# A change to a kernel

A Trainium2 kernel in raw Bass. Each change is traced through the code before it is run; then its result is given, and at the end why.

## The inputs

From the reference program:

~~~python
D_MODEL = 1024
BATCH = 1
SEQ = 1024
DEPTH = 2
DEC_BATCH = 8
DEC_SEQ = 1
PAST_LEN = 8192
PAGE_SIZE = 128
N_EVEN = (DEPTH + 1) // 2
N_ODD = DEPTH // 2
S5_WIDTH = D_MODEL // 2
S5_GROUP = 16
S5_GROUPS = S5_WIDTH // S5_GROUP
S5_STATE = 64
MLA_HEADS = 16
MLA_NOPE = 64
MLA_ROPE = 32
MLA_V = 64
MLA_Q_LORA = 384
MLA_KV_LORA = 256
MLA_THETA = 10000.0
MLA_SCALE = 1.0 / math.sqrt(MLA_NOPE + MLA_ROPE)
SWA_HEADS = 16
SWA_KV_HEADS = 4
SWA_HD = 64
SWA_GQ = SWA_HEADS // SWA_KV_HEADS
WINDOW = 128
ROT_DIM = SWA_HD // 4
ROPE_THETA = 500000.0
SWA_SCALE = 1.0 / math.sqrt(SWA_HD)
D_FF = 2816
CONV_W = 3
EPS = 1e-6
NEG = -1e30
Q_BLOCK = 128
EVEN_IN = S5_WIDTH + MLA_Q_LORA + MLA_KV_LORA + MLA_ROPE
EVEN_MIX = S5_WIDTH + MLA_HEADS * MLA_V
ODD_IN = (SWA_HEADS + 2 * SWA_KV_HEADS) * SWA_HD
ODD_MIX = SWA_HEADS * SWA_HD
kernel_name = 'hybrid_s5_mla_swa_convffn_step'
~~~

The reference program's inputs, by name, type and shape:

~~~text
x_prompt: float32 [1, 1024, 1024]
x_sample: float32 [8, 1, 1024]
page_table: int32 [8, 64]
state_s5_re: float32 [1, 8, 32, 64]
state_s5_im: float32 [1, 8, 32, 64]
cache_mla_ckv: float32 [1, 640, 128, 256]
cache_mla_krope: float32 [1, 640, 128, 32]
cache_swa_k: float32 [1, 8, 128, 4, 64]
cache_swa_v: float32 [1, 8, 128, 4, 64]
state_ffn_conv: float32 [2, 8, 2, 2816]
norm_mix: float32 [2, 1024]
norm_ffn: float32 [2, 1024]
final_norm: float32 [1024]
e_w_in: float32 [1, 1024, 1184]
e_s5_lam_re: float32 [1, 32, 64]
e_s5_lam_im: float32 [1, 32, 64]
e_s5_log_dt: float32 [1, 32]
e_s5_b_re: float32 [1, 32, 64, 16]
e_s5_b_im: float32 [1, 32, 64, 16]
e_s5_c_re: float32 [1, 32, 16, 64]
e_s5_c_im: float32 [1, 32, 16, 64]
e_s5_d: float32 [1, 512]
e_s5_w_glu: float32 [1, 512, 512]
e_s5_b_glu: float32 [1, 512]
e_q_norm: float32 [1, 384]
e_w_uq: float32 [1, 384, 16, 96]
e_kv_norm: float32 [1, 256]
e_w_uk: float32 [1, 256, 16, 64]
e_w_uv: float32 [1, 256, 16, 64]
e_w_out: float32 [1, 1536, 1024]
o_w_in: float32 [1, 1024, 1536]
o_sinks: float32 [1, 16]
o_w_out: float32 [1, 1024, 1024]
f_w_gate: float32 [2, 1024, 2816]
f_w_up: float32 [2, 1024, 2816]
f_conv_w: float32 [2, 3, 2816]
f_conv_b: float32 [2, 2816]
f_w_down: float32 [2, 2816, 1024]
~~~

## The kernel

This version passes the check below. Parts that the changes do not touch are left out, as marked.

~~~python
import math
from contextlib import ExitStack
import numpy as np
import concourse.bass as bass
from concourse import mybir
F32 = mybir.dt.float32
F32R = mybir.dt.float32r
I32 = mybir.dt.int32
ALU = mybir.AluOpType
ACT = mybir.ActivationFunctionType
AX = mybir.AxisListType.X
P = 128
D = 1024
KD = D // P
T = 1024
NS = 8
NT = T + NS
TT = NT // 3
# ... lines 19 to 47 left out
    def link(self, ins):
        self.mark(ins)
        self.settle()
# ... lines 51 to 56 left out
class Slabs:
    def __init__(self, nc, sb, sem, ones):
        self.nc, self.ones = nc, ones
        self.raw = sb("slab_raw", [P, 2, KD, P])
# ... lines 61 to 68 left out
        self.rows = 0
# ... lines 70 to 73 left out
    def load(self, sp, s, n, kc, src):
        sp.wait_ge(self.split_done[s], n + 1)
        sp.dma_start(self.raw[:, s, 0:kc, :], src).then_inc(self.raw_in[s], 16)
    def high(self, act, s, n, kc, rows):
        act.wait_ge(self.raw_in[s], (n + rows) * 16 + 16)
        act.wait_ge(self.mm_done[s], n + 1)
        self.nc.scalar.copy(self.hi[:, s, 0:kc, :], self.raw[:, s, 0:kc, :]).then_inc(self.hi_done[s], 1)
    def low(self, pool, s, n, kc):
        pool.wait_ge(self.hi_done[s], n + 1)
        self.nc.gpsimd.tensor_tensor(self.lo[:, s, 0:kc, :], self.raw[:, s, 0:kc, :],
                                     self.hi[:, s, 0:kc, :].bitcast(F32), ALU.subtract).then_inc(self.split_done[s], 1)
    def split(self, pool, s, n, kc):
        nc, raw = self.nc, self.raw[:, s, 0:kc, :]
        hi = self.hi[:, s, 0:kc, :]
        pool.wait_ge(self.raw_in[s], (n + self.rows) * 16 + 16)
        pool.wait_ge(self.mm_done[s], n + 1)
        one = self.ones[:, 0:1].unsqueeze(2).broadcast_to((P, kc, P))
        nc.gpsimd.tensor_tensor(hi, raw, one, ALU.mult).then_inc(self.hi_done[s], 1)
        pool.wait_ge(self.hi_done[s], n + 1)
        nc.gpsimd.tensor_tensor(self.lo[:, s, 0:kc, :], raw, hi.bitcast(F32),
                                ALU.subtract).then_inc(self.split_done[s], 1)
    def products(self, pe, s, n, kc, x_hi, x_lo, before=()):
# ... lines 96 to 98 left out
        for k in range(kc):
# ... lines 100 to 102 left out
            for t in range(3):
                cols = slice(t * TT, (t + 1) * TT)
                nc.tensor.matmul(out[:, t, 0:TT], a, x_hi(k)[:, cols], start=k == 0, stop=False)
                nc.tensor.matmul(out[:, t, 0:TT], b, x_hi(k)[:, cols], start=False, stop=False)
                last = nc.tensor.matmul(out[:, t, 0:TT], a, x_lo(k)[:, cols], start=False, stop=k == kc - 1)
        last.then_inc(self.mm_done[s], 1)
def build(nc, A, O):
    with ExitStack() as outer:
        def scope(ctx):
            def sb(name, shape, dt=F32):
                return ctx.enter_context(nc.sbuf_tensor("sb_" + name, shape, dt))
            def ps(name, shape, dt=F32):
                return ctx.enter_context(nc.psum_tensor("ps_" + name, shape, dt))
            return sb, ps
        def sem(name):
            return outer.enter_context(nc.semaphore(name))
        osb, _ = scope(outer)
        const_in = sem("const_in")
        ones = osb("ones", [P, P])
        slabs = Slabs(nc, osb, sem, ones)
# ... lines 123 to 130 left out
        def at(name, slot, shape, dt=F32, skip=0):
            return nc.alloc_sbuf_tensor_at("sb_" + name, shape, dt, offset=AT + slot * NT * 4 + skip)
# ... lines 133 to 136 left out
        V = nc.vector
# ... lines 138 to 140 left out
        with nc.Block() as block:
# ... lines 142 to 149 left out
            def _(dve):
                nc.vector.memset(ones[:, :], 1.0)
                nc.vector.memset(eps[:, :], EPS)
                for s in range(2):
                    dve.sem_inc(slabs.split_done[s], 1)
                    dve.sem_inc(slabs.mm_done[s], 1)
                    dve.sem_inc(slabs.free[s], 1)
# ... lines 157 to 168 left out
        def norm_dve(dve, i, m, x, gain, acc, sq):
            if gain is not None:
                dve.wait_ge(norm_hi, 8 * (i // 2) + m + 1)
                V.scalar_tensor_tensor(out=lo(m), in0=x, scalar=gain, in1=hi(m).bitcast(F32),
                                       op0=ALU.mult, op1=ALU.subtract).then_inc(norm_lo, 1)
# ... lines 174 to 178 left out
        def norm_sums(pe, i, acc, dst, t):
# ... lines 180 to 182 left out
            nc.tensor.matmul(dst(t), ones[:, :], acc[:, t * TT:(t + 1) * TT], start=True, stop=True).then_inc(norm_sum, 1)
# ... lines 184 to 218 left out
        with ExitStack() as ctx:
# ... lines 220 to 234 left out
            swap_lanes = [q ^ 16 for q in range(32)]
            thirds = [slice(t * TT, (t + 1) * TT) for t in range(3)]
            evacuated = lambda eng, q: eng.wait_ge(slabs.free[q % 2], n0 + q // 2 + 2)
            with nc.Block() as block:
# ... lines 239 to 263 left out
                def _(pe):
                    def lat_sums(i, a, *ts):
                        pe.wait_ge(lat_added, (2, 3)[i])
                        for t in ts:
                            if t == 2:
                                pe.wait_ge(lat_root, 3 * i + 1)
                            nc.tensor.matmul(tot(t), ones[:, :], a[:, thirds[t]], start=True, stop=True).then_inc(lat_sum, 1)
# ... lines 271 to 282 left out
                def _(act):
# ... lines 284 to 298 left out
                    nc.scalar.copy(v3(z[:, tile(0), :]), slabs.out[:, 0, :, 0:TT]).then_inc(slabs.free[0], 1)
# ... lines 300 to 314 left out
                def _(dve):
# ... lines 316 to 383 left out
                    dve.sem_inc(tab_done, 1)
# ... lines 385 to 390 left out
                    pr, pi = (lambda e: pw[:, 0, e, :]), (lambda e: pw[:, 1, e, :])
                    ar, ai = pr(1), pi(1)
# ... lines 393 to 396 left out
                    def power(e, a, b):
                        V.tensor_tensor(v1, pr(a), pr(b), ALU.mult)
                        V.tensor_tensor(v2, pi(a), pi(b), ALU.mult)
                        V.tensor_tensor(va, pr(a), pi(b), ALU.mult)
                        tt(am, pi(a), pr(b), ALU.mult)
                        tt(pr(e), v1, v2, ALU.subtract)
# ... lines 403 to 408 left out
                    ts(am, ar, 1.0, None, ALU.subtract)
                    tt(den, v1, v2, ALU.add)
                    ch.link(V.reciprocal(den, den))
                    for out, a, b, op in ((zr, am, ai, ALU.add), (zi, ai, am, ALU.subtract)):
# ... lines 413 to 422 left out
                    ch.link(V.stream_shuffle(kr_s[:, :], kr, swap_lanes))
# ... lines 424 to 430 left out
        outer.enter_context(mid)
        zsb, _ = scope(mid)
        mix5 = zsb("mix5", [P, 4, NT])
        mixa = zsb("mixa", [P, 8, NT])
        qs = zsb("mla_qs", [NOPE + ROPE, H, NS])
        sel = zsb("dec_sel", [P, H])
        wukT = z[0:NOPE, 0:4, :].rearrange("p a t -> p (a t)")[:, 0:H * KVL].rearrange("p (h c) -> p h c", h=H)
        wuv = slabs.raw.rearrange("p s k m -> p s (k m)")
        dec_w_in, pages_in = sem("dec_w_in"), sem("dec_pages_in")
# ... lines 440 to 447 stand in the diff
            for dst, src in ((wq, "w_uq"), (wkv, "w_ukv")):
                sp.dma_start(dst[:, :, :], A[src][bass.ds(gi, 1)].rearrange("a p k c -> p (a k) c")).then_inc(mla_in, 16)
        bg, glu_in = at("glu_b", 26, [P, 4], skip=3968), sem("glu_w_in")
        wg = slabs.raw.rearrange("p s k c -> p (s k c)").rearrange("p (m k c) -> p m k c", m=4, k=4)
        with ExitStack() as ctx:
            _, ps = scope(ctx)
# ... lines 454 to 462 left out
            last, sp_out = few("s5_last", [P, 2, NTILE5]), few("s5_pout", [P, 2, NTILE5])
# ... lines 464 to 466 left out
            tm = [slabs.raw.rearrange("p s k c -> p (s k c)"), g.rearrange("p r k c -> p (r k c)"),
# ... lines 468 to 475 left out
            rows4 = [slice(32 * k, 32 * k + 32) for k in range(4)]
            with nc.Block() as block:
# ... lines 478 to 488 left out
                def _(pe):
                    MM = nc.tensor.matmul
# ... lines 491 to 495 left out
                    for r in range(2):
                        for m in range(4):
                            for k in range(4):
                                mm = MM(bank[:, k, (r * 4 + m) * NS:(r * 4 + m + 1) * NS], bw[rows4[k], m, r, :],
                                        z[rows4[k], m, T:NT], start=True, stop=True)
                    mm.then_inc(bus_done, 1)
                    for l in range(1, LC):
                        b0 = (0, 6, 4, 6)[l]
# ... lines 504 to 508 left out
                        for r in range(2):
                            for m in range(4):
                                mm = nc.tensor.transpose(bank[:, b0 + r, m * P:(m + 1) * P],
# ... lines 512 to 529 left out
                    def local(q):
                        b0 = 4 + 2 * (q % 2)
# ... lines 532 to 542 left out
                    def carried(q):
                        b0 = 4 + 2 * (q % 2)
# ... lines 545 to 580 left out
                def _(act):
                    ch = Chain(act, act_chain, chain_at["act"])
                    act.wait_ge(bt_done, 1)
                    for r in range(2):
                        nc.scalar.copy(bpow[:, 0, r, :, :].rearrange("p a b -> p (a b)"), bank[:, 4 + r, :]).then_inc(bt_ev, 1)
                    for m in range(4):
                        nc.scalar.copy(u4[:, m, :, :], z[:, m, 0:T].rearrange("p (c j) -> p j c", j=LC)).then_inc(u_ready, 1)
                    for l in range(1, LC):
                        b0 = (0, 6, 4, 6)[l]
                        act.wait_ge(wst_done, l)
                        for r in range(2):
                            nc.scalar.copy(wst[:, l - 1, r, :, :].rearrange("p a b -> p (a b)"), bank[:, b0 + r, :]).then_inc(wst_ev, 1)
                    for q in range(4):
                        b0 = 4 + 2 * (q % 2)
# ... lines 595 to 603 left out
                def _(dve):
# ... lines 605 to 624 left out
                    pr, pi = (lambda e: pw[:, 0, e, :]), (lambda e: pw[:, 1, e, :])
# ... lines 626 to 639 left out
                    dve.sem_inc(bpow_done, 3)
# ... lines 641 to 649 left out
                    dve.sem_inc(cz_done, 1)
# ... lines 651 to 657 left out
                    V.tensor_tensor(ca[:, :, 1, :, :], ws(2, 4), ws(3, 4), ALU.subtract).then_inc(ca_done, 1)
# ... lines 659 to 669 left out
                    for q in range(4):
# ... lines 671 to 680 left out
                        first = ch.n
# ... lines 682 to 684 left out
                        upto(first)
# ... lines 686 to 688 left out
                        dve.sem_inc(s_read, 1)
                        ch.mark(V.tensor_tensor(w[2], w[2], w[3], ALU.subtract))
                        fourth = ch.n
                        for part, ready in ((0, third), (1, fourth)):
                            upto(ready)
                            for k in range(4):
                                m = V.tensor_tensor_scan(g[:, part, k, :], mag4[:, 4 * q + k:4 * q + k + 1].broadcast_to((P, NC5)),
# ... lines 696 to 706 left out
                        V.tensor_tensor(hh[:, q % 2, 0, :, 4:NC5 + 4], w[0], w[2], ALU.subtract)
                        upto(ch.n)
                        ch.link(V.tensor_tensor(hh[:, q % 2, 1, :, 4:NC5 + 4], w[1], w[3], ALU.add))
                        dve.sem_inc(h_done, 1)
                        V.tensor_copy(last[:, :, 4 * q:4 * q + 4], hh[:, q % 2, :, :, NC5 + 3])
# ... lines 712 to 714 left out
                    b8 = lambda v: v.unsqueeze(2).broadcast_to((P, NTILE5, NS))
                    for r, (zs, zo, a0, a1, op) in enumerate(((zr, zi, ar, ai, ALU.subtract), (zi, zr, ai, ar, ALU.add))):
# ... lines 717 to 724 left out
                    dve.sem_inc(hs_done, 1)
                    for r, (a0, a1, op) in enumerate(((zr, zi, ALU.subtract), (zi, zr, ALU.add))):
                        V.tensor_tensor(v1, last[:, 0, :], a0, ALU.mult)
                        tt(v2, last[:, 1, :], a1, ALU.mult)
                        tt(sp_out[:, r, :], v1, v2, op)
                    dve.sem_inc(fin_done, 1)
                    chain_at["dve"] = ch.n
        with ExitStack() as ctx:
            _, ps = scope(ctx)
            gate = at("glu_gate", 4, [P, 4, NT])
            out = ps("glu_out", [P, 2, 3, 512])
            mm_done, gate_done = sem("glu_mm_done"), sem("glu_gate_done")
            with nc.Block() as block:
                @block.sync
                def _(sp):
                    sp.dma_start(rot[:, :, :], A["rot_mla"]).then_inc(rot_in, 16)
                    fetch_heads(sp, 0)
                    sp.dma_start(mask[:, :, :], A["masks"]).then_inc(mask_in, 16)
                @block.tensor
                def _(pe):
# ... lines 745 to 751 stand in the diff
                                                           mix5[:, k, t * TT:(t + 1) * TT], start=k == 0, stop=k == 3)
# ... lines 753 to 758 stand in the diff
                        nc.scalar.activation(gate[:, m, :].rearrange("p (a b) -> p a b", a=3), out[:, m % 2, :, 0:TT],
# ... lines 760 to 774 stand in the diff
            rs, rinv, diag = sb("mla_rs", [P, 2, 4]), sb("mla_rinv", [P, 4]), sb("mla_diag", [P, 2, 2, P])
            over = sb("mla_over", [P, 1, P])
            bank = ps("mla_bank", [P, 8, 512])
            proj = sem("mla_proj")
            act_ev, dve_ev, qs_done = sem("mla_act_ev"), sem("mla_dve_ev"), sem("mla_qs_done")
            s_done, mx_done, exp_done = sem("mla_s"), sem("mla_mx"), sem("mla_exp")
# ... lines 781 to 786 stand in the diff
                qb = ((0, 7), (1, 6), (2, 5), (3, 4))[qd % 4][big]
                return qd, big, hh, qb, 2 * (qd // 4) + hh
            def batches(u):
                qd, big, hh, qb, _ = unit(u)
                b = 6 * qd + 3 * hh + big
                return [(b + j, 4 * j, min(4, qb + 1 - 4 * j)) for j in range(1 + big)]
            def score(u):
                _, big, hh, qb, _ = unit(u)
                s = bank[:, 2 * hh:2 * hh + 2, :].rearrange("p a b -> p (a b)") if big else bank[:, 4, :]
                return s[:, 0:(qb + 1) * P]
            last_of = lambda pr: 4 * (pr // 2) + 2 + pr % 2
            split3 = lambda ap: ap.rearrange("p (a b) -> p a b", a=3)
            split2 = lambda ap: ap.rearrange("p (a b) -> p a b", a=2)
            with nc.Block() as block:
                @block.sync
                def _(sp):
# ... lines 803 to 838 stand in the diff
                        queries(0, 3)
                        pe.wait_ge(act_ev, gi * 5 + 1)
                        queries(1, 0)
                        pe.wait_ge(o_done, gi * NPAIR + 1)
                        keys(0, 6)
                        pe.wait_ge(act_ev, gi * 5 + 2)
                        keys(1, 3)
                        for v, b0 in enumerate((5, 6, 7, 0)):
                            if v == 1:
                                pe.wait_ge(dve_ev, gi * 5 + 3)
# ... lines 849 to 856 stand in the diff
                            if big and u >= 4:
                                pe.wait_ge(exp_done, gi * UNITS + (u - 2))
                            elif not big and u >= 2:
                                pe.wait_ge(exp_done, gi * UNITS + u)
                            for c0 in range(0, (qb + 1) * P, 512):
                                c1 = min((qb + 1) * P, c0 + 512)
                                m = MM(score(u)[:, c0:c1], qg[:, h, qb * P:(qb + 1) * P], kg[:, h, c0:c1], start=True, stop=True)
                            m.then_inc(s_done, 1)
                        def turn(u):
                            qd, big, hh, qb, h = unit(u)
                            pe.wait_ge(exp_done, gi * UNITS + (u + 2))
                            for b, b0, nb in batches(u):
                                if b >= 2:
                                    pe.wait_ge(t_ev, gi * NB + b)
                                for q in range(nb):
                                    m = nc.tensor.transpose(bank[:, 5 + b % 2, q * P:(q + 1) * P],
                                                            prob[big][:, hh, (b0 + q) * P:(b0 + q + 1) * P], ident[:, :])
                                m.then_inc(t_done, 1)
                        def values(pr):
                            u = last_of(pr)
                            qd, big, _, qb, h = unit(u)
                            pe.wait_ge(t_ev, gi * NB + (batches(u)[-1][0] + 2))
                            pe.wait_ge(o_done, gi * NPAIR + (pr + 1))
                            for kb in range(qb + 1):
                                for hh in range(2):
# ... lines 882 to 888 stand in the diff
                            m.then_inc(pv_done, 1)
                        pe.wait_ge(act_ev, gi * 5 + 3)
                        scores(0)
                        pe.wait_ge(act_ev, gi * 5 + 5)
                        scores(1)
                        pe.wait_ge(dve_ev, gi * 5 + 5)
                        for u in range(UNITS + 1):
                            if u + 2 < UNITS:
                                scores(u + 2)
                            if u < UNITS:
                                turn(u)
                            if u >= 3 and u % 4 in (3, 0):
                                values((u - 3) // 4 * 2 + (u % 4 == 0))
                @block.scalar
                def _(act):
                    act.sem_inc(exp_done, 1)
# ... lines 905 to 911 stand in the diff
                        m.then_inc(act_ev, 1)
                        act.wait_ge(proj, gi * NPROJ + 5)
                        for hh in range(2):
                            m = nc.scalar.copy(split2(kg[0:NOPE, 2 + hh, :]), bank[hh * NOPE:(hh + 1) * NOPE, 3:5, :])
                        m.then_inc(act_ev, 1)
                        for v, b0 in ((1, 6), (3, 0)):
                            act.wait_ge(proj, gi * NPROJ + (6 + v))
                            nc.scalar.copy(vg[:, 2 * v:2 * v + 2, :], split2(bank[:, b0, :])).then_inc(act_ev, 1)
# ... lines 920 to 927 left out
                        def turned(u):
                            qd, big, hh, qb, _ = unit(u)
                            if qd >= 2:
                                act.wait_ge(pv_done, gi * NPAIR + (2 * (qd - 2) + big + 1))
                            for b, b0, nb in batches(u):
                                act.wait_ge(t_done, gi * NB + (b + 1))
                                nc.scalar.copy(probT[big][:, qd % 2, hh, b0:b0 + nb, :],
# ... lines 935 to 941 left out
                def _(dve):
                    ch = Chain(dve, dve_chain, chain_at["dve"])
                    dve.sem_inc(o_done, 1)
                    V.tensor_copy(kg[NOPE:QK, :, :], z[0:ROPE, 9, 0:T].unsqueeze(1).broadcast_to((ROPE, HG, T)))
                    dve.wait_ge(mask_in, 16)
                    dve.wait_ge(rot_in, 16)
                    n0 = ch.n
                    PER = 2 + 2 * UNITS + NPAIR
# ... lines 950 to 957 stand in the diff
                            m = V.tensor_tensor(qg[NOPE:QK, h, :], ra[r0, :], rb[r0, :], ALU.add)
                        m.then_inc(dve_ev, 1)
                        dve.wait_ge(proj, gi * NPROJ + 3)
                        for hh in range(2):
                            m = V.tensor_copy(split3(qg[0:NOPE, 2 + hh, :]), bank[hh * NOPE:(hh + 1) * NOPE, 0:3, 0:TT])
                        m.then_inc(dve_ev, 1)
                        dve.wait_ge(proj, gi * NPROJ + 4)
# ... lines 965 to 967 left out
                        for v, b0 in ((0, 5), (2, 7)):
                            dve.wait_ge(proj, gi * NPROJ + (6 + v))
                            V.tensor_copy(vg[:, 2 * v:2 * v + 2, :], split2(bank[:, b0, :])).then_inc(dve_ev, 1)
                        def maximum(u):
                            qd, big, hh, qb, _ = unit(u)
                            s, c = score(u), slice(u % 4, u % 4 + 1)
# ... lines 974 to 978 left out
                        def inverse(pr):
                            big = pr % 2
                            dve.wait_ge(exp_done, gi * UNITS + (last_of(pr) + 2))
                            V.reciprocal(rinv[:, 2 * big:2 * big + 2],
                                         rs[:, pr // 2 % 2, 2 * big:2 * big + 2]).then_inc(rinv_done, 1)
                        def outputs(pr):
                            qd, big, _, qb, _ = unit(last_of(pr))
                            dve.wait_ge(pv_done, gi * NPAIR + (pr + 1))
# ... lines 987 to 990 left out
                        dve.wait_ge(act_ev, gi * 5 + 2)
# ... lines 992 to 1003 left out
        rotary.close()
# ... lines 1005 to 1008 left out
        with ExitStack() as ctx:
# ... lines 1010 to 1029 left out
            pv_done, o_ev, own_done, own_ev = sem("dec_pv"), sem("dec_o_ev"), sem("dec_own"), sem("dec_own_ev")
# ... lines 1031 to 1039 left out
            def fetch_sp(sp, w):
                if w >= CKS:
                    sp.wait_ge(pv_done, w - CKS + 1)
                for g in range(4):
                    fetch(sp, mybir.EngineType.SP, w, g, sp_pages)
            def fetch_act(act, w):
                if w >= CKS:
                    act.wait_ge(pv_done, w - CKS + 1)
                for g in range(4):
                    fetch(act, mybir.EngineType.Activation, w, g, act_pages)
            with nc.Block() as block:
# ... lines 1051 to 1057 left out
                def _(pe):
                    MM = nc.tensor.matmul
# ... lines 1060 to 1085 left out
                    def scores(w, half):
                        if w % NU == 0 and half == 0:
                            pe.wait_ge(q_ready, w // NU + 1)
                        pe.wait_ge(turned, 2 * w + half + 1)
# ... lines 1090 to 1098 left out
                    def values(w):
# ... lines 1100 to 1110 left out
                        m.then_inc(pv_done, 1)
# ... lines 1112 to 1159 left out
                def _(dve):
# ... lines 1161 to 1179 left out
                    dve.sem_inc(dve_i, 1)
# ... lines 1181 to 1207 left out
                    def outputs(w):
                        n, k = w // NU, slice(w % 2, w % 2 + 1)
                        dve.wait_ge(pv_done, w + 1)
# ... lines 1211 to 1224 left out
                    dve.sem_inc(dve_i, 1)
# ... lines 1226 to 1242 left out
                    dve.sem_inc(dve_i, 1)
# ... lines 1244 to 1249 left out
                    dve.sem_inc(dve_i, 1)
# ... lines 1251 to 1257 left out
        HK, HT, QT = KD // 2, NT // 2, NT // 4
# ... lines 1259 to 1281 left out
        a_hi, a_lo = g_parts[3]
# ... lines 1283 to 1293 left out
        def one(f):
# ... lines 1295 to 1315 left out
        def x_act(act, layer, m, gain, n_ffn, highs=()):
# ... lines 1317 to 1330 left out
            nc.scalar.copy(T2(k, 0), T2f(k)).then_inc(x_hi_done, 1)
            nc.scalar.mul(B22(k, 0), x[:, m, HALF[1]], g_m).then_inc(x_hi_done, 1)
            nc.scalar.copy(T3(k, 0), T3f(k)).then_inc(x_hi_done, 1)
            act.wait_ge(x_f32, XF * layer + HK + 3 * k + 3)
            nc.scalar.copy(T4(k, 0), T4f(k)).then_inc(x_hi_done, 1)
        def x_dve(dve, layer, m, gain):
# ... lines 1337 to 1339 left out
            def low(piece, k, src, n, scalar=None):
                dve.wait_ge(x_hi_done, n_h + n)
                hi_f = piece(k, 0).bitcast(F32)
                if scalar is None:
                    V.tensor_tensor(piece(k, 1), src, hi_f, ALU.subtract).then_inc(x_lo_done, 1)
                else:
                    V.scalar_tensor_tensor(out=piece(k, 1), in0=src, scalar=scalar, in1=hi_f, op0=ALU.mult,
                                           op1=ALU.subtract).then_inc(x_lo_done, 1)
            first, second = halves(m)
            if m < HK:
                V.tensor_tensor(T1f(m), first, second, ALU.subtract).then_inc(x_f32, 1)
# ... lines 1351 to 1357 left out
            V.scalar_tensor_tensor(out=t3, in0=second, scalar=g_m, in1=t3, op0=ALU.mult, op1=ALU.subtract).then_inc(x_f32, 1)
# ... lines 1359 to 1362 left out
            V.scalar_tensor_tensor(out=t4, in0=first, scalar=g_m, in1=t2, op0=ALU.mult, op1=ALU.subtract).then_inc(x_f32, 1)
# ... lines 1364 to 1366 left out
        def x_dve_last(dve, layer):
            for k in range(HK):
                t4 = T4f(k)
                dve.wait_ge(x_hi_done, XH * layer + 2 * HK + 6 * k + 6)
                V.tensor_tensor(T4(k, 1), t4, T4(k, 0).bitcast(F32), ALU.subtract).then_inc(x_lo_done, 1)
        def w_sum(dve, at_pair, q):
# ... lines 1373 to 1376 left out
            elif q == 1:
                dve.wait_ge(slabs.raw_in[0], n(16, 16 * W_BEFORE[at_pair.layer] + 16))
                dve.wait_ge(ffn_sum, n(4, 1))
                V.tensor_tensor(wt2[:, :, :], wt[:, :, :], w_gate[0], ALU.subtract).then_inc(ffn_sum, 1)
            elif q == 2:
                dve.wait_ge(ffn_lo, n(7, 2))
                dve.wait_ge(ffn_sum, n(4, 2))
                V.tensor_tensor(wt[:, :, :], wt2[:, :, :], w_gate[1], ALU.subtract).then_inc(ffn_sum, 1)
            else:
                V.tensor_tensor(w_up[0], w_gate[0], w_up[0], ALU.subtract).then_inc(ffn_sum, 1)
        def w_high(act, at_pair, q):
# ... lines 1388 to 1398 left out
            nc.scalar.copy(w_slot(slabs.hi, q), W_FROM[q]).then_inc(ffn_hi, 1)
        def ffn_sp(sp, layer, n):
# ... lines 1401 to 1403 left out
            rows = lambda f, s: A["f_w_gu"][layer, one(f), s].rearrange("a p k m -> p (a k) m")
            def keep(p):
                sp.wait_ge(ffn_a, p.n(1, 1))
                sp.dma_start(a_dram[layer, one(p.f())].rearrange("a p t -> p (a t)"), c[:, :]).then_inc(ffn_out, 16)
            for s in range(2):
                sp.wait_ge(slabs.split_done[s], n + 1)
                sp.dma_start(slabs.raw[:, s, :, :], rows(0, s)).then_inc(slabs.raw_in[s], 16)
            def next_rows(p):
                for s in range(2):
                    sp.wait_ge(ffn_lo, p.n(7, 6 + s))
                    sp.dma_start(slabs.raw[:, s, :, :], rows(p.f(1), s)).then_inc(slabs.raw_in[s], 16)
# ... lines 1415 to 1440 left out
        def ffn_pool(pool, layer, n):
            slabs.rows += KF
            with pool.Fori(0, KF) as ci:
                p = Pair(layer, 0, ci)
                for q in range(7):
                    pool.wait_ge(ffn_hi, p.n(7, q + 1))
                    nc.gpsimd.tensor_tensor(w_slot(slabs.lo, q), W_FROM[q], w_slot(slabs.hi, q).bitcast(F32),
                                            ALU.subtract).then_inc(ffn_lo, 1)
# ... lines 1449 to 1464 left out
        def ffn_sums(pe, i):
            pe.wait_ge(norm_added, 7 * i + 7)
            for t in range(3):
                nc.tensor.matmul(ffn_sum_at(t), ones[:, :], acc[:, t * TT:(t + 1) * TT], start=True, stop=True).then_inc(norm_sum, 1)
        def ffn_roots(act, i):
            norm_roots(act, i, ffn_sum_at, D)
        def ffn_pe(pe, layer, n, i, last_pair=None):
            bA, bB, bC, bD = ffn_banks()
            bank_of = (bA, bC, bB, bA, bD, bA, bC)
            def product(p, q, paced=False):
                pe.wait_ge(ffn_lo, p.n(7, q + 1))
                whi, wlo = w_slot(slabs.hi, q), w_slot(slabs.lo, q)
                for k in range(HK):
                    if paced:
                        pe.wait_ge(x_lo_done, x_lo_count(layer, q, k))
                    for h in range(2):
                        cols = slice(h * QT, (h + 1) * QT)
# ... lines 1482 to 1535 left out
        def a_high(act, layer, grp, ks):
            for k in ks:
                act.wait_ge(ffn_scaled, layer * KF + FIRST[grp] + k + 1)
                nc.scalar.copy(g_parts[grp][0][:, k, :], g_f32[grp][:, k, :]).then_inc(ffn_ahi, 1)
# ... lines 1540 to 1544 left out
        def a_low(dve, layer, grp, k):
            dve.wait_ge(ffn_ahi, layer * KF + FIRST[grp] + k + 1)
            a_h, a_l = (t[:, k, :] for t in g_parts[grp])
            V.tensor_tensor(a_l, g_f32[grp][:, k, :], a_h.bitcast(F32), ALU.subtract).then_inc(ffn_alo, 1)
        def ffn_act(act, layer, n, i):
            bA, bB, bC, bD = ffn_banks()
            def pair(p, kind, held=()):
                nxt = Pair(layer, p.f0 + 1, p.ci)
                last = kind == "last"
                tap = lambda q: taps[:, one(p.f()), q:q + 1].rearrange("p a b -> p (a b)")
                act.wait_ge(ffn_mm, p.n(7, 1))
                nc.scalar.copy(two(s1), bA).then_inc(ffn_copied, 1)
# ... lines 1557 to 1608 left out
        def ffn_dve(dve, ch, layer, n, i, x, last, count=KD):
            bA, bB, bC, bD = ffn_banks()
            CH = 5
            def pair(p, kind, held=()):
# ... lines 1613 to 1617 left out
                def up_sums():
# ... lines 1619 to 1622 left out
                    V.tensor_tensor(two(vb), two(s1), bC, ALU.subtract).then_inc(ffn_left, 1)
# ... lines 1624 to 1656 left out
                if kind == "first":
# ... lines 1658 to 1664 left out
                    V.tensor_tensor(two(g_half[1]), two(vb), bD, ALU.subtract).then_inc(ffn_left, 1)
# ... lines 1666 to 1768 left out
        def out_parts(act, src, p, passes, n):
# ... lines 1770 to 1772 left out
            for k in range(4):
                nc.scalar.copy(m_parts(p, passes)[0][:, k, :], src(k)).then_inc(part_hi, 1)
        def out_rests(dve, src, p, passes, p0):
            for k in range(4):
                dve.wait_ge(part_hi, p0 + 4 * p + k + 1)
                m_hi, m_lo = m_parts(p, passes)
                V.tensor_tensor(m_lo[:, k, :], src(k), m_hi[:, k, :].bitcast(F32),
                                ALU.subtract).then_inc(part_lo, 1)
# ... lines 1781 to 1827 left out
        with ExitStack() as ctx:
# ... lines 1829 to 1835 left out
            with nc.Block() as block:
# ... lines 1837 to 1879 left out
                def _(act):
# ... lines 1881 to 1889 left out
                    for v in range(4):
                        act.wait_ge(vt_done, v + 1)
                        nc.scalar.copy(vn[:, 2 * v:2 * v + 2, :].rearrange("p a b -> p (a b)"), extra[:, v % 2, :]).then_inc(vt_ev, 1)
                @block.vector
                def _(dve):
# ... lines 1895 to 1909 left out
                    for q in range(12):
# ... lines 1911 to 1914 left out
                        dve.sem_inc(slabs.free[q % 2], 1)
# ... lines 1916 to 1923 left out
        with ExitStack() as ctx:
# ... lines 1925 to 1947 left out
            pv_done, o_ev = sem("swa_pv_done"), sem("swa_o_ev")
# ... lines 1949 to 1955 left out
            with nc.Block() as block:
                @block.sync
                def _(sp):
# ... lines 1959 to 1970 left out
                    with sp.Fori(0, 3) as i:
                        for s in range(2):
                            sp.wait_ge(pv_done, i * UN + (4 * s + 6))
# ... lines 1974 to 1978 left out
                def _(pe):
                    MM = nc.tensor.matmul
                    pe.sem_inc(t_done, 4)
                    pe.sem_inc(pv_done, 2)
                    pe.wait_ge(mask_done, 1)
                    def scores(i, j):
                        s, p, half = units[j]
# ... lines 1986 to 2006 left out
                    def values(i, j):
                        s, p, half = units[j]
# ... lines 2009 to 2016 left out
                        m.then_inc(pv_done, 1)
# ... lines 2018 to 2034 left out
                def _(act):
                    act.sem_inc(exp_done, 2)
                    act.sem_inc(ta_ev, 1)
                    act.sem_inc(o_ev, 2)
# ... lines 2039 to 2046 left out
                    def turned(i, j):
                        act.wait_ge(t_done, i * 2 * UN + (2 * j + 5))
                        act.wait_ge(pv_done, i * UN + (j + 1))
                        nc.scalar.copy(probT[:, j % 2, 0, :], bank[:, 4, :]).then_inc(ta_ev, 1)
                    def outputs(i, j):
                        s, p, half = units[j]
                        c0 = 4 * p + 2 * half
                        act.wait_ge(pv_done, i * UN + (j + 3))
# ... lines 2055 to 2071 left out
                def _(dve):
                    V = nc.vector
                    ch = Chain(dve, dve_chain, chain_at["dve"])
                    dve.sem_inc(td_ev, 1)
# ... lines 2076 to 2081 left out
                    def maximum(i, j):
                        s, p, half = units[j]
# ... lines 2084 to 2092 left out
                        V.tensor_tensor(heads(dsm), sink, heads(m4), ALU.subtract).then_inc(mx_done, 1)
# ... lines 2094 to 2101 left out
                    def turned(i, j):
                        dve.wait_ge(t_done, i * 2 * UN + (2 * j + 6))
                        dve.wait_ge(pv_done, i * UN + (j + 1))
# ... lines 2105 to 2135 left out
            with nc.Block() as block:
# ... lines 2137 to 2140 left out
                def _(pe):
                    MM = nc.tensor.matmul
# ... lines 2143 to 2158 left out
                    MM(bank[:, 3, 0:P], ones[:, :], dg[:, :], start=True, stop=True).then_inc(pe1, 1)
                    pe.wait_ge(ac1, 1)
                    MM(bank[:, 4, 0:P], ones[:, :], s_sb[:, :], start=True, stop=True).then_inc(pe1, 1)
# ... lines 2162 to 2178 left out
                def _(dve):
# ... lines 2180 to 2206 left out
                    V.tensor_tensor(nh(es1[:, :]), sink, nh(m_all[:, :]), ALU.subtract).then_inc(dv1, 1)
# ... lines 2208 to 2225 left out
        with ExitStack() as ctx:
# ... lines 2227 to 2268 left out
            def spread(pe, t):
                pe.wait_ge(end_dg, t + 1)
                nc.tensor.matmul(end_scale(t), ones[0:TQ, :], rstd[0:TQ, thirds[t]], start=True, stop=True).then_inc(end_spread, 1)
# ... lines 2272 to 2366 left out
def _rotary(width, rows, theta, positions, rotated=None):
    half = width // 2
# ... lines 2369 to 2458 left out
    return tuple(c(a) for a in (
        y[:T][None], y[T:][:, None], s5p[0], s5p[1], ckv[:T][None, None], kr[:T][None, None],
        k[:P].reshape(1, 1, P, KVH, HD), v[:P].reshape(1, 1, P, KVH, HD), pc,
        s5s[0], s5s[1], ckv[T:].reshape(1, NS, 1, KVL), kr[T:].reshape(1, NS, 1, ROPE),
        k[P:].reshape(1, NS, 1, KVH, HD), v[P:].reshape(1, NS, 1, KVH, HD), sc))
~~~

## The check

Each version is built for the chip and then run in the instruction-level simulator with its race detector on. The run must end, and the outputs must be finite and agree with the reference within bounds. A version can fail by a data race, a semaphore race, a deadlock, NaN or inf, wrong values, a read of memory that it has not written, or a refusal by the build. The simulator fills memory that was never written with NaN and refuses most reads of bytes that still belong to an earlier tile.

## Change 1, to the kernel above

~~~diff
--- before.py
+++ after.py
@@ -440,8 +440,16 @@
         rotary = ExitStack()
         outer.enter_context(rotary)
         rot = rotary.enter_context(nc.sbuf_tensor("sb_rot_mla", [P, 2, NT], F32))
+        W_AT = nc.sbuf_base
         wq, wkv = (rotary.enter_context(nc.sbuf_tensor("sb_mla_" + n, s, F32)) for n, s in
                    (("wq", [P, 3, 3 * P]), ("wkv", [P, 2, 4 * P])))
+        wq_lo = nc.alloc_sbuf_tensor_at("sb_mla_wq_lo", [P, 3, 3 * P], F32R, offset=W_AT)
+        wkv_lo = nc.alloc_sbuf_tensor_at("sb_mla_wkv_lo", [P, 2, 4 * P], F32R, offset=W_AT + 9 * P * 4)
+        wq_hi, wkv_hi = (rotary.enter_context(nc.sbuf_tensor("sb_mla_" + n, s, F32R)) for n, s in
+                         (("wq_hi", [P, 3, 3 * P]), ("wkv_hi", [P, 2, 4 * P])))
+        lat_lo = at("lat_lo", -6, [P, 5, NT], F32R)
+        lat_hi = [at(f"lat_hi{c}", slot, [P, NT], F32R) for c, slot in enumerate((-8, -7, -11, 10, 11))]
+        LAT_COLS = (NT, NT, NT, T, T)
         mask = rotary.enter_context(nc.sbuf_tensor("sb_mla_mask", [P, 2, P], F32))
         mla_in, mask_in, rot_in = sem("mla_w_in"), sem("mask_in"), sem("rot_in")
         def fetch_heads(sp, gi):
@@ -745,7 +753,7 @@
                     pe.wait_ge(glu_in, 32)
                     for m in range(4):
                         if m >= 2:
-                            pe.wait_ge(gate_done, m - 1)
+                            pe.wait_ge(gate_done, 7 + m - 1)
                         for t in range(3):
                             for k in range(4):
                                 last_mm = nc.tensor.matmul(out[:, m % 2, t, 0:TT], wg[:, m, k, :],
@@ -753,6 +761,12 @@
                         last_mm.then_inc(mm_done, 1)
                 @block.scalar
                 def _(act):
+                    for c in range(5):
+                        cols = slice(0, LAT_COLS[c])
+                        nc.scalar.copy(lat_hi[c][:, cols], z[:, 4 + c, cols]).then_inc(gate_done, 1)
+                    act.wait_ge(mla_in, 32)
+                    nc.scalar.copy(wq_hi[:, :, :], wq[:, :, :]).then_inc(gate_done, 1)
+                    nc.scalar.copy(wkv_hi[:, :, :], wkv[:, :, :]).then_inc(gate_done, 1)
                     act.wait_ge(glu_in, 32)
                     for m in range(4):
                         act.wait_ge(mm_done, m + 1)
@@ -760,15 +774,22 @@
                                              ACT.Sigmoid, bias=bg[:, m:m + 1]).then_inc(gate_done, 1)
                 @block.vector
                 def _(dve):
+                    for c in range(5):
+                        cols = slice(0, LAT_COLS[c])
+                        dve.wait_ge(gate_done, c + 1)
+                        V.tensor_tensor(lat_lo[:, c, cols], z[:, 4 + c, cols], lat_hi[c][:, cols].bitcast(F32), ALU.subtract)
+                    for q, (lo_w, w, hi_w) in enumerate(((wq_lo, wq, wq_hi), (wkv_lo, wkv, wkv_hi))):
+                        dve.wait_ge(gate_done, 6 + q)
+                        V.tensor_tensor(lo_w[:, :, :], w[:, :, :], hi_w[:, :, :].bitcast(F32), ALU.subtract)
                     dve.wait_ge(mm_done, 4)
                     for m in range(4):
-                        dve.wait_ge(gate_done, m + 1)
+                        dve.wait_ge(gate_done, 7 + m + 1)
                         nc.vector.tensor_tensor(mix5[:, m, :], mix5[:, m, :], gate[:, m, :], ALU.mult)
         HG, QK = 4, NOPE + ROPE
         with ExitStack() as ctx:
             sb, ps = scope(ctx)
             qg, kg, vg = sb("mla_q", [QK, HG, NT]), sb("mla_k", [QK, HG, T]), sb("mla_v", [P, QB, HG * DV])
-            qraw, ra, rb = sb("mla_qraw", [P, NT]), z[:, 0, :], z[:, 1, :]
+            qraw, ra, rb = slabs.raw.rearrange("p s k m -> p (s k m)")[:, 0:NT], z[:, 0, :], z[:, 1, :]
             prob = [sb("mla_prob_s", [P, 2, 512]), sb("mla_prob_l", [P, 2, T])]
             probT = [sb("mla_probT_s", [P, 2, 2, 4, P]), sb("mla_probT_l", [P, 2, 2, QB, P])]
             mx, nmx = sb("mla_mx", [P, 4]), sb("mla_nmx", [P, 4])
@@ -781,6 +802,8 @@
             t_done, t_ev, rinv_done, diag_done = sem("mla_t"), sem("mla_t_ev"), sem("mla_rinv"), sem("mla_diag")
             pv_done, o_done = sem("mla_pv"), sem("mla_o")
             UNITS, NPROJ, NB, NPAIR = 32, 9, 48, 16
+            SPLIT_AT, DIAGS = 8, NPAIR + 4
+            DIAG0 = DIAGS + 1 - SPLIT_AT - 4
             swap_lanes = [q ^ 16 for q in range(32)]
             def unit(u):
                 qd, big, hh = u // 4, u % 2, u // 2 % 2
@@ -803,36 +826,63 @@
                     with sp.Fori(0, 3) as gi:
                         sp.wait_ge(proj, gi * NPROJ + NPROJ)
                         fetch_heads(sp, gi + 1)
+                    sp.wait_ge(proj, 4 * NPROJ)
                     sp.wait_ge(dve_ev, 4 * 5)
                     sp.dma_start(wukT[:, :, :], A["w_ukT"]).then_inc(dec_w_in, 16)
                     sp.dma_start(wuv[:, :, :], A["w_uv"]).then_inc(dec_w_in, 16)
                     sp.dma_start(sel[:, :], A["sel"]).then_inc(dec_w_in, 16)
                 @block.gpsimd
                 def _(pool):
-                    with pool.Fori(0, 4) as gi:
-                        for pr in range(NPAIR):
+                    def next_weights(gi):
+                        pool.wait_ge(mla_in, gi * 32 + 64)
+                        for hi_w, w in ((wq_hi, wq), (wkv_hi, wkv)):
+                            one = ones[:, 0:1].unsqueeze(2).broadcast_to(tuple(w.shape))
+                            nc.gpsimd.tensor_tensor(hi_w[:, :, :], w[:, :, :], one, ALU.mult).then_inc(diag_done, 1)
+                        pool.wait_ge(diag_done, gi * DIAGS + (DIAG0 + SPLIT_AT + 2))
+                        for lo_w, w, hi_w in ((wq_lo, wq, wq_hi), (wkv_lo, wkv, wkv_hi)):
+                            nc.gpsimd.tensor_tensor(lo_w[:, :, :], w[:, :, :], hi_w[:, :, :].bitcast(F32),
+                                                    ALU.subtract).then_inc(diag_done, 1)
+                    def diagonals(gi, prs):
+                        for pr in prs:
                             big = pr % 2
                             pool.wait_ge(rinv_done, gi * NPAIR + (pr + 1))
                             nc.gpsimd.tensor_tensor(diag[:, big], ident[:, :].unsqueeze(1).broadcast_to((P, 2, P)),
                                                     rinv[:, 2 * big:2 * big + 2].unsqueeze(2).broadcast_to((P, 2, P)),
                                                     ALU.mult).then_inc(diag_done, 1)
+                    pool.sem_inc(diag_done, DIAG0)
+                    with pool.Fori(0, 3) as gi:
+                        diagonals(gi, range(SPLIT_AT))
+                        next_weights(gi)
+                        diagonals(gi, range(SPLIT_AT, NPAIR))
+                    diagonals(3, range(SPLIT_AT))
+                    pool.wait_ge(pv_done, 3 * NPAIR + SPLIT_AT)
+                    pool.sem_inc(diag_done, 4)
+                    diagonals(3, range(SPLIT_AT, NPAIR))
                 @block.tensor
                 def _(pe):
                     MM = nc.tensor.matmul
                     with pe.Fori(0, 4) as gi:
+                        def in_parts(out, a, b, first, last):
+                            (a_hi, a_lo), (b_hi, b_lo) = a, b
+                            MM(out, a_hi, b_hi, start=first, stop=False)
+                            MM(out, a_lo, b_hi, start=False, stop=False)
+                            return MM(out, a_hi, b_lo, start=False, stop=last)
+                        latent = lambda c, cols: (lat_hi[c][:, cols], lat_lo[:, c, cols])
                         def queries(tile, b0):
+                            rows = slice(tile * P, (tile + 1) * P)
                             for t in range(3):
                                 for k in range(3):
-                                    m = MM(bank[:, b0 + t, 0:TT], wq[:, k, tile * P:(tile + 1) * P],
-                                           z[:, 4 + k, t * TT:(t + 1) * TT], start=k == 0, stop=k == 2)
+                                    m = in_parts(bank[:, b0 + t, 0:TT], (wq_hi[:, k, rows], wq_lo[:, k, rows]),
+                                                 latent(k, slice(t * TT, (t + 1) * TT)), k == 0, k == 2)
                             m.then_inc(proj, 1)
                         def keys(tile, b0):
+                            rows = slice(tile * P, (tile + 1) * P)
                             for t in range(2):
                                 for k in range(2):
-                                    m = MM(bank[:, b0 + t, :], wkv[:, k, tile * P:(tile + 1) * P],
-                                           z[:, 7 + k, t * 512:(t + 1) * 512], start=k == 0, stop=k == 1)
+                                    m = in_parts(bank[:, b0 + t, :], (wkv_hi[:, k, rows], wkv_lo[:, k, rows]),
+                                                 latent(3 + k, slice(t * 512, (t + 1) * 512)), k == 0, k == 1)
                             m.then_inc(proj, 1)
-                        pe.wait_ge(mla_in, gi * 32 + 32)
+                        pe.wait_ge(diag_done, gi * DIAGS + 1)
                         pe.wait_ge(exp_done, gi * UNITS + 1)
                         queries(2, 0)
                         pe.wait_ge(t_ev, gi * NB + 1)
@@ -849,8 +899,8 @@
                             for half in range(2):
                                 tok = slice((2 * v + half) * P, (2 * v + half + 1) * P)
                                 for k in range(2):
-                                    m = MM(bank[:, b0, half * 256:half * 256 + 256], z[:, 7 + k, tok],
-                                           wkv[:, k, 2 * P:4 * P], start=k == 0, stop=k == 1)
+                                    m = in_parts(bank[:, b0, half * 256:half * 256 + 256], latent(3 + k, tok),
+                                                 (wkv_hi[:, k, 2 * P:4 * P], wkv_lo[:, k, 2 * P:4 * P]), k == 0, k == 1)
                             m.then_inc(proj, 1)
                         def scores(u):
                             qd, big, hh, qb, h = unit(u)
@@ -882,7 +932,7 @@
                                     MM(bank[hh * DV:(hh + 1) * DV, 7, big * 256:big * 256 + P],
                                        vg[:, kb, (h - 1 + hh) * DV:(h + hh) * DV], probT[big][:, qd % 2, hh, kb, :],
                                        start=kb == 0, stop=kb == qb)
-                            pe.wait_ge(diag_done, gi * NPAIR + (pr + 1))
+                            pe.wait_ge(diag_done, gi * DIAGS + (DIAG0 + pr + 1 + (4 if pr >= SPLIT_AT else 0)))
                             for hh in range(2):
                                 m = MM(bank[hh * DV:(hh + 1) * DV, 7, big * 256 + P:big * 256 + 2 * P], ones[:, 0:DV],
                                        diag[:, big, hh, :], start=True, stop=True)
@@ -905,7 +955,7 @@
                     act.sem_inc(t_ev, 1)
                     with act.Fori(0, 4) as gi:
                         act.wait_ge(proj, gi * NPROJ + 1)
-                        nc.scalar.copy(split3(qraw[:, :]), bank[:, 0:3, 0:TT]).then_inc(act_ev, 1)
+                        nc.scalar.copy(split3(qraw), bank[:, 0:3, 0:TT]).then_inc(act_ev, 1)
                         act.wait_ge(proj, gi * NPROJ + 2)
                         for hh in range(2):
                             m = nc.scalar.copy(split3(qg[0:NOPE, hh, :]), bank[hh * NOPE:(hh + 1) * NOPE, 3:6, 0:TT])
@@ -950,8 +1000,8 @@
                     with dve.Fori(0, 4) as gi:
                         ch.n, ch.local = n0 + gi * PER, 0
                         dve.wait_ge(act_ev, gi * 5 + 1)
-                        V.tensor_tensor(ra, qraw[:, :], rot[:, 0, :], ALU.mult)
-                        ch.link(V.stream_shuffle(rb, qraw[:, :], swap_lanes))
+                        V.tensor_tensor(ra, qraw, rot[:, 0, :], ALU.mult)
+                        ch.link(V.stream_shuffle(rb, qraw, swap_lanes))
                         ch.link(V.tensor_tensor(rb, rb, rot[:, 1, :], ALU.mult))
                         for h in range(HG):
                             r0 = slice(32 * h, 32 * h + 32)
~~~

### Trace

1. The hunks, in order.
- 440: adds `W_AT`; `wq_lo`, `wkv_lo` (F32R) placed at `W_AT` and `W_AT + 9*P*4`; `wq_hi`, `wkv_hi`; `lat_lo` at slot -6 (5 slots); `lat_hi` at slots -8, -7, -11, 10, 11; `LAT_COLS`.
- 745: the PE wait on `gate_done` moves up by 7.
- 753: ScalarE gains 5 copies into `lat_hi` and 2 into `wq_hi`, `wkv_hi`, each adding 1 to `gate_done`.
- 760: VectorE gains 7 subtractions into `lat_lo`, `wq_lo`, `wkv_lo`; its gate wait moves up by 7; `qraw` moves into `slabs.raw`.
- 781: `SPLIT_AT` = 8, `DIAGS` = 20, `DIAG0` = 9.
- 803: SP also waits `proj >= 36`; GpSimd gains `next_weights`, two `sem_inc` on `diag_done` and a peeled last group; the projections use `in_parts`; the PE waits on `diag_done` in place of `mla_in`.
- 849: value projections through `in_parts`.
- 882: new count in the PE wait on `diag_done`.
- 905, 950: `qraw` is used as an access pattern.

2. Aliasing. `wq` is 3·384·4 = 4608 bytes per partition and `9*P*4` = 4608, so `wq_lo` and `wkv_lo` lie on the bytes of `wq` and `wkv`, provided `nc.sbuf_base` is the next free address. The subtractions then run in place, with input and output covering identical ranges. Each low tensor is written under its own name before the PE reads it: by VectorE for group 0, by GpSimd for groups 1 to 3.

3. `gate_done` in the GLU block. ScalarE gives counts 1 to 5 (`lat_hi`), 6 and 7 (weights, behind `act.wait_ge(mla_in, 32)`), then 8 to 11 (gates). VectorE waits c+1, then 6 and 7, then 8 to 11. Does the in-place write of `wq_lo` overtake ScalarE's read of `wq`? `dve.wait_ge(gate_done, 6 + q)` closes it. The PE at m = 2 waits 8, which is gate 0, and at m = 3 waits 9, gate 1, the readers of `out[:, m % 2]`. Only ScalarE increments, and the Trainium skill page "PSUM — Partial Sum Buffer" gives its queue as strict FIFO.

4. Slots. `lat_lo` covers -6 to -2, and `lat_hi` -8, -7, -11, 10, 11, with no overlap among them. `gate` covers 4 to 7 and `bg` sits in 26. The value of `AT`, the extent of `z` and the other slot tenants are left out. Slots 10 and 11 are written over T columns only, and `keys` and the value projections read columns up to 1024, inside that range. The space total cannot be formed: 8704 bytes are added and 4128 for `qraw` are freed.

5. `qraw` in `slabs.raw`. `wg` shares those bytes, and its last reader is the previous block. The DMA into `wuv` overwrites them after `sp.wait_ge(dve_ev, 4 * 5)`; the `qraw` reads precede the first `dve_ev` increment of group 3 through `ch.link`. The DMA into `wukT` lands on `z` slots 0 to 3, which hold `ra` and `rb`, under the same wait.

6. `diag_done` counts on GpSimd. The opening `sem_inc` gives 9. In group 0, diagonals 0 to 7 give 10 to 17, the two high parts 18 and 19, and the internal wait is 9+8+2 = 19. The two low parts give 20 and 21, and diagonals 8 to 15 give 22 to 29. Group 1 starts from 29 = 20+9. In group 3, starting from 69, diagonals give 70 to 77, `sem_inc(diag_done, 4)` gives 81, and the rest give 82 to 89.

7. PE waits against those counts. `values(pr)` waits gi·20+10+pr below 8 (10 to 17) and gi·20+14+pr from 8 on (22 to 29); group 3 ends at 89, which is reached. The group-start wait is gi·20+1: 1 is met by the opening 9, and 21, 41, 61 are the `wkv_lo` writes of the group before. Every value names the intended increment.

8. The two sequencer increments. The same skill page warns that a sequencer instruction waits only for dispatch of earlier work. The opening 9 has no earlier increment in this block to overtake. The 4 in group 3 could overtake diagonal 7, so that 77 is met early; `pool.wait_ge(pv_done, 56)` holds it until `values(7)` has finished, which is after the PE passed its wait on 77. The jump from 77 to 81 satisfies no pending wait, since the next is 82.

9. Refetch against readers. SP waits `proj >= gi*9+9`, so all nine projections of group gi have read `wq_hi`, `wq_lo`, `wkv_hi`, `wkv_lo` before the DMA overwrites the low bytes. GpSimd waits `mla_in >= gi*32+64`: 64, 96, 128. The count 64 needs both DMAs in full, and the next pair cannot be issued before `proj` reaches 18, which needs count 21. The write of `wq_hi` follows the PE reads through `proj`, SP, the DMA and `mla_in`. The low writes follow the high writes through the wait on 19, and each GpSimd core reads its own partitions.

10. Deadlock. `next_weights(0)` needs `proj >= 9`, given at the start of group 0 without any diagonal. Diagonal 8 follows with no further wait than `rinv_done`. In group 3, `pv_done >= 56` needs `values(7)`, which needs 77, already issued ahead of that wait. `proj` reaches 36 in group 3. No cycle arises.

11. Reuse of `diag[:, big]` is still gated by `rinv_done`, with unchanged values; the VectorE lines that tie it to `pv_done` are left out.

12. Accumulation. Each output gets `start` only on its first matmul at k = 0. In the value projections, half 1 starts after half 0 has had its last matmul, so clearing the bank's bits harms no open group. The dropped term is low times low.

13. Operands. GpSimd touches only SBUF. Writers of F32R are engine instructions (`nc.scalar.copy`, `tensor_tensor`), and all `in_parts` operands are F32R on both sides, with K = 128, starting at partition 0. The DMA still targets the F32 names `wq` and `wkv`, so it does not cast. Free sizes 336, 512 and 256 fit one bank. On a rule for an F32R tensor that aliases a DMA destination, the Trainium skill does not say.

14. Weighing. No printed line shows a fault. The riskiest new access is the in-place GpSimd write of `wq_lo` and `wkv_lo` between a DMA and the next group's matmuls; `pool.wait_ge(mla_in, gi * 32 + 64)` closes one side and `pe.wait_ge(diag_done, gi * DIAGS + 1)` the other. Residual risk lies in the unprinted slot map, the space total and a build check on the aliased F32R bytes. The forecast is a pass.

Verdict before the run: it passes the check (chance of passing: 66 in 100).

### Result

The version passed the check. It also gave the right result on a Trainium2 chip.

## Why change 1 passed

A near version failed with a semaphore race:

~~~text
SemaphoreRace: Pool (I-2296) increments semaphore 179:mla_diag from 77 to 81 and is not ordered after PE (I-2858)'s wait for it >= 76, which can be met by Pool (I-2293) (incremented it to 76) and also by this update: on hardware the wait may pass after either.
~~~

From that version to this one:

~~~diff
--- before.py
+++ after.py
@@ -856,4 +856,5 @@
                         diagonals(gi, range(SPLIT_AT, NPAIR))
                     diagonals(3, range(SPLIT_AT))
+                    pool.wait_ge(pv_done, 3 * NPAIR + SPLIT_AT)
                     pool.sem_inc(diag_done, 4)
                     diagonals(3, range(SPLIT_AT, NPAIR))
~~~

The weakest point was the bare `pool.sem_inc(diag_done, 4)` in the peeled last group, which stands in for the four increments of `next_weights`. In group 3 the diagonals raise `diag_done` from 69 to 70 through 77, the jump gives 81, and `values(pr)` waits for 70+pr when pr is below 8.

The near version lacks `pool.wait_ge(pv_done, 3 * NPAIR + SPLIT_AT)`. Its message names the jump from 77 to 81 (I-2296) and the PE wait for 76 (I-2858). By the count that wait is `values(6)`, meant for diagonal 6, likely I-2293.

The message rests on the deciding rule: a wait that two increments can meet, with the second ordered neither after it nor after the increments that it counted, is a race. The Trainium skill page "PSUM — Partial Sum Buffer" gives the hardware reason: a sequencer instruction waits only for dispatch of earlier work. With 75 landed, the added 4 gives 79, and the PE could read `diag` before it is written. That was not run on a chip.

The added line waits for 56, the increment that ends `values(7)`. The PE issues it after its waits for 70 through 77, so the jump can meet none of them. Groups 0 to 2 need no such line, because their four increments are attached to `tensor_tensor` instructions.

The trace in hindsight. The forecast was right. Step 8 decided it: it named the jump from 77 to 81 and closed it with `pool.wait_ge(pv_done, 56)`, on the counts of steps 6 and 7. It spoke only of the wait on 77; the message names the wait on 76, which the same line covers. A number in step 13 is false: it gives a free size of 336, but `TT` is 1032 // 3 = 344, which still fits one bank.

Steps 4 and 11 rested on left-out lines, and step 2 on a guess about `nc.sbuf_base`. The pass settles the slot map, the space total, the `diag` reuse and the build's acceptance of the aliased F32R bytes. The right result on the chip shows that the in-place split held in that run.

To carry over. When a peeled loop trip replaces instruction-attached increments with a bare `sem_inc`, list every wait on that semaphore at or below the value after the jump, and check that a wait or an explicit drain ahead of the `sem_inc` orders it after each of them, or after the increments that each of them counts.
